# A change to a kernel

A Trainium2 kernel in Tile. Each change is traced through the code before it is run; then its result is given, and at the end why.

## The inputs

From the reference program:

~~~python
D_MODEL = 1024
BATCH = 1
SEQ = 1024
DEPTH = 1
MIX_WIDTH = D_MODEL
HG_WIDTH = MIX_WIDTH // 2
HG_HEAD_DIM = 128
HG_HEADS = HG_WIDTH // HG_HEAD_DIM
GL_WIDTH = MIX_WIDTH - HG_WIDTH
GL_HEADS = 4
GL_DV = GL_WIDTH // GL_HEADS
GL_DK = GL_DV // 2
GL_QK = GL_HEADS * GL_DK
GATE_RANK = 16
GATE_TAU = 16.0
CHUNK = 16
N_GROUPS = 8
EXPERTS_PER_GROUP = 8
N_EXPERTS = N_GROUPS * EXPERTS_PER_GROUP
TOP_K = 2
D_EXPERT = D_MODEL // 2
MOE_BLOCK = 128
DEEPNORM_ALPHA = (2.0 * DEPTH) ** 0.25
DEEPNORM_BETA = (8.0 * DEPTH) ** -0.25
LN_EPS = 1e-5
IN_SPLITS = (HG_WIDTH, HG_WIDTH, HG_WIDTH, HG_WIDTH, GL_QK, GL_QK, GL_WIDTH, GATE_RANK, GL_WIDTH)
IN_COLS = sum(IN_SPLITS)
kernel_name = 'hymba_hgrn2_gla_hmoe_deepnorm'
_drawn_inputs = setup_inputs
def setup_inputs(seed: int = 0) -> dict:
    key = jax.random.key(seed)
    ks = jax.random.split(key, 20)
    L = DEPTH
    f32 = jnp.float32
    def nrm(k, shape, scale):
        return jax.random.normal(k, shape, f32) * scale
    col_scale = jnp.concatenate([jnp.full((n,), DEEPNORM_BETA if i in (2, 6) else 1.0, f32)
                                 for i, n in enumerate(IN_SPLITS)])
    return {
        'x': nrm(ks[0], (BATCH, SEQ, D_MODEL), 1.0),
        'w_in': nrm(ks[1], (L, D_MODEL, IN_COLS), D_MODEL ** -0.5) * col_scale,
        'w_a2': nrm(ks[2], (L, GATE_RANK, GL_QK), GATE_RANK ** -0.5),
        'b_a': nrm(ks[3], (L, GL_QK), 0.1),
        'lb_logits': nrm(ks[4], (L + 1, HG_WIDTH), 0.5),
        'norm_h': 1.0 + nrm(ks[5], (L, HG_WIDTH), 0.02),
        'norm_g': 1.0 + nrm(ks[6], (L, GL_WIDTH), 0.02),
        'w_out': nrm(ks[7], (L, MIX_WIDTH, D_MODEL), MIX_WIDTH ** -0.5 * DEEPNORM_BETA),
        'ln1_g': 1.0 + nrm(ks[8], (L, D_MODEL), 0.02),
        'ln1_b': nrm(ks[9], (L, D_MODEL), 0.02),
        'w_group_router': nrm(ks[10], (L, D_MODEL, N_GROUPS), D_MODEL ** -0.5),
        'w_expert_router': nrm(ks[11], (L, D_MODEL, N_EXPERTS), D_MODEL ** -0.5),
        'w_gate': nrm(ks[12], (L, N_EXPERTS, D_MODEL, D_EXPERT), D_MODEL ** -0.5 * DEEPNORM_BETA),
        'w_up': nrm(ks[13], (L, N_EXPERTS, D_MODEL, D_EXPERT), D_MODEL ** -0.5 * DEEPNORM_BETA),
        'w_down': nrm(ks[14], (L, N_EXPERTS, D_EXPERT, D_MODEL), D_EXPERT ** -0.5 * DEEPNORM_BETA),
        'ln2_g': 1.0 + nrm(ks[15], (L, D_MODEL), 0.02),
        'ln2_b': nrm(ks[16], (L, D_MODEL), 0.02),
    }
def setup_inputs(seed=0):
    import zlib
    import numpy as np
    out = dict(_drawn_inputs(seed))
    spreads = {}
    factors = {'w_a2': 2.684,
     'b_a': 6.441,
     'norm_h': 8.0,
     'norm_g': 8.0,
     'ln1_g': 2.947,
     'ln1_b': 2.803,
     'ln2_g': 2.863,
     'ln2_b': 2.858}
    for name, (base, spread) in spreads.items():
        noise = np.random.default_rng([zlib.crc32(name.encode()), seed]).standard_normal(out[name].shape)
        drawn = base * np.exp(spread * noise) if base else spread * noise
        out[name] = __import__('jax').numpy.asarray(drawn.astype(out[name].dtype))
    for name, factor in factors.items():
        out[name] = (out[name] * factor).astype(out[name].dtype)
    return out
~~~

## The kernel

This version passes the check below. Parts that the changes do not touch are left out, as marked.

~~~python
from contextlib import ExitStack
import numpy as np
import concourse.bass as bass
import concourse.tile as tile
from concourse import mybir
from concourse._compat import with_exitstack
F32 = mybir.dt.float32
F32R = mybir.dt.float32r
BF = mybir.dt.bfloat16
I32 = mybir.dt.int32
AF = mybir.ActivationFunctionType
OP = mybir.AluOpType
AX = mybir.AxisListType
PSUM = bass.MemoryType.PSUM
T = 1024
D = 1024
NT = T // 128
KT = D // 128
NH = 8
NE = 64
FF = 512
CAP = 64
OVB = 128
NOV = 31
ALPHA = 2.0 ** 0.25
EPS = 1e-5
BIG = 4096.0
C_ID, C_TRI, C_SL64, C_SL128, C_TOK, C_TOKN, C_I8, C_BLK, C_MSK, NCONST = np.cumsum(
    [0, 128, 128, 64, 128, 8, 8, 8, 32, 160]).tolist()
def shape_constants():
# ... lines 31 to 43 left out
    c[:, C_BLK:C_BLK + 32] = np.arange(32)[None, :]
    return c
@with_exitstack
def mixer_moe_kernel(ctx: ExitStack, tc: tile.TileContext, x_in, xT_in, wf_in, wv_in, wvg_in, wa2_in,
# ... lines 48 to 50 left out
    V, S, G, PE = nc.vector, nc.scalar, nc.gpsimd, nc.tensor
    cpool = ctx.enter_context(tc.tile_pool(name="consts", bufs=1))
    voap = ctx.enter_context(tc.tile_pool(name="voa", bufs=1))
    dram = ctx.enter_context(tc.tile_pool(name="dram", bufs=1, space=bass.MemoryType.DRAM))
    cst = cpool.tile([128, C_MSK], F32, name="cst")
    cols = cpool.tile([128, 18], F32, name="cols")
    ident = cst[:, C_ID:C_ID + 128]
    VOA = voap.tile([128, NT, NH, 128], F32, name="VOA")
    x1d = dram.tile([T, D], F32, name="x1d")
    lb = cpool.tile([128, 4], F32, name="lb")
    oml = cpool.tile([128, 4], F32, name="oml")
    def rstd_of(pool, var, n, nm, between=lambda: None):
        ve = pool.tile([128, n], F32, name=nm + "ve")
        V.tensor_scalar(ve, var, EPS, None, op0=OP.add)
        y = pool.tile([128, n], F32, name=nm + "y")
        t = pool.tile([128, n], F32, name=nm + "t")
        V.tensor_scalar(t.bitcast(I32), ve.bitcast(I32), 1, None, op0=OP.logical_shift_right)
        V.tensor_scalar(y.bitcast(I32), t.bitcast(I32), -1.0, float(0x5F3759DF), op0=OP.mult, op1=OP.add)
        for _ in range(3):
# ... lines 70 to 74 left out
            between()
        return y
    xpool = tc.alloc_tile_pool(name="xT", bufs=1, side="right")
    xh = xpool.tile([128, KT, T], F32R, name="xh")
    xl = xpool.tile([128, KT, T], F32R, name="xl")
    psA = ExitStack()
    ps_proj = psA.enter_context(tc.tile_pool(name="ps_proj", bufs=2, space=PSUM))
    ps_tr = psA.enter_context(tc.tile_pool(name="ps_tr", bufs=2, space=PSUM))
    ps_sc = psA.enter_context(tc.tile_pool(name="ps_sc", bufs=2, space=PSUM))
    ps_ou = psA.enter_context(tc.tile_pool(name="ps_ou", bufs=2, space=PSUM))
    gl = ExitStack()
    mc = gl.enter_context(tc.tile_pool(name="mixc", bufs=1))
    wa2 = mc.tile([128, 256], F32, name="wa2")
    mskf = mc.tile([128, 160], F32, name="mskf")
    mski = mc.tile([128, 160], I32, name="mski")
    gaT = mc.tile([128, 256], F32, name="gaT")
    with tc.tile_pool(name="wv", bufs=2) as wvp, tc.tile_pool(name="xraw", bufs=3) as xrp:
        def load_x(q):
            ts = slice(q * 128, (q + 1) * 128)
            xr = xrp.tile([128, KT, 128], F32, name="xr")
            nc.sync.dma_start(xr, xT_in[q])
            S.copy(xh[:, :, ts], xr)
            V.tensor_tensor(xl[:, :, ts], xr, xh[:, :, ts], OP.subtract)
        def load_wv(b, parts):
            n = 272 if b == 3 else 256
            src = wvg_in if b == 3 else wv_in[b]
            raw = wvp.tile([128, KT, n], F32, name="wvr", padded_shape=[128, KT, 272])
            hi = wvp.tile([128, KT, n], F32R, name="wvh", padded_shape=[128, KT, 272])
            lo = wvp.tile([128, KT, n], F32R, name="wvl", padded_shape=[128, KT, 272])
            for i in range(parts):
                ks = slice(i * KT // parts, (i + 1) * KT // parts)
                S.dma_start(raw[:, ks], src[:, ks])
            for i in range(parts):
                ks = slice(i * KT // parts, (i + 1) * KT // parts)
                S.copy(hi[:, ks], raw[:, ks])
                V.tensor_tensor(lo[:, ks], raw[:, ks], hi[:, ks], OP.subtract)
            return n, hi, lo
        load_x(0)
        wv0 = load_wv(0, 4)
        for q in range(1, 8):
            load_x(q)
            if q == 2:
                nc.sync.dma_start(cst, const_in[:, :C_MSK])
                nc.sync.dma_start(mskf, const_in[:, C_MSK:])
                nc.sync.dma_start(cols, cols_in)
                nc.sync.dma_start(wa2, wa2_in)
        V.tensor_copy(mski, mskf)
        sm = wvp.tile([128, 4], F32, name="sm", bufs=1)
        e0 = wvp.tile([128, 4], F32, name="e0", bufs=1)
        e1 = wvp.tile([128, 4], F32, name="e1", bufs=1)
        V.tensor_tensor(sm, cols[:, 0:4], cols[:, 4:8], OP.max)
        V.tensor_tensor(e0, cols[:, 0:4], sm, OP.subtract)
        V.tensor_tensor(e1, cols[:, 4:8], sm, OP.subtract)
        S.activation(e0, e0, AF.Exp)
        S.activation(e1, e1, AF.Exp)
        V.tensor_tensor(e1, e0, e1, OP.add)
        V.reciprocal(e1, e1)
        V.tensor_tensor(lb, e0, e1, OP.mult)
        V.tensor_scalar(oml, lb, -1.0, 1.0, op0=OP.mult, op1=OP.add)
        for b in range(4):
            n, hi, lo = wv0 if b == 0 else load_wv(b, 1)
            gps = ps_tr.tile([16, 512], F32, name="trp") if b == 3 else None
            for t in range(NT):
                ps = ps_proj.tile([128, 512], F32, name="pp")
                ts = slice(t * 128, (t + 1) * 128)
                for k in range(KT):
                    PE.matmul(ps[:, :n], xh[:, k, ts], hi[:, k], start=(k == 0), stop=False)
                    PE.matmul(ps[:, :n], xh[:, k, ts], lo[:, k], start=False, stop=False)
                    PE.matmul(ps[:, :n], xl[:, k, ts], hi[:, k], start=False, stop=(k == KT - 1))
                nc.any.tensor_copy(VOA[:, t, 2 * b:2 * b + 2].rearrange("p h d -> p (h d)"), ps[:, :256])
                if b == 3:
                    ga = xrp.tile([128, 16], F32, name="ga")
                    S.copy(ga, ps[:, 256:272])
                    q = t % 4
                    PE.transpose(gps[:, q * 128:(q + 1) * 128], ga, ident)
                    if q == 3:
                        for g in range(2):
                            r = 64 * (t // 4) + 32 * g
                            S.copy(gaT[r:r + 16], gps[:, g * 256:g * 256 + 256])
                        if t == 3:
                            gps = ps_tr.tile([16, 512], F32, name="trp")
    pers = gl.enter_context(tc.tile_pool(name="pers", bufs=1))
    g1 = gl.enter_context(tc.tile_pool(name="gla1", bufs=1))
    g2 = gl.enter_context(tc.tile_pool(name="gla2", bufs=2))
    small = gl.enter_context(tc.tile_pool(name="small", bufs=2))
    wst = tc.alloc_tile_pool(name="wst", bufs=2, side="right")
    Kb = [pers.tile([128, T], F32, name=f"Kb{i}") for i in range(2)]
    Qb = [pers.tile([128, T], F32, name=f"Qb{i}") for i in range(2)]
    Ab = [pers.tile([128, NT, 128], F32, name=f"Ab{i}") for i in range(2)]
    Sg = [pers.tile([128, 256], F32, name=f"Sg{i}") for i in range(2)]
    for t_ in Kb + Qb + Ab + Sg:
        G.memset(t_, 0.0)
    def project(blk, evac):
        raw = wst.tile([128, KT, 128], F32, name="wr")
        nc.sync.dma_start(raw, wf_in[blk])
        hi = wst.tile([128, KT, 128], F32R, name="wh")
        lo = wst.tile([128, KT, 128], F32R, name="wl")
        S.copy(hi, raw)
        V.tensor_tensor(lo, raw, hi, OP.subtract)
        for n in range(2):
            ps = ps_proj.tile([128, 512], F32, name="pp")
            ts = slice(n * 512, (n + 1) * 512)
            for k in range(KT):
                PE.matmul(ps, hi[:, k], xh[:, k, ts], start=(k == 0), stop=False)
                PE.matmul(ps, hi[:, k], xl[:, k, ts], start=False, stop=False)
                PE.matmul(ps, lo[:, k], xh[:, k, ts], start=False, stop=(k == KT - 1))
            evac(ps, ts)
    ones = pers.tile([128, 128], F32, name="ones")
    G.memset(ones, 1.0)
    flip = [0]
    def gla(h0, nh, q, k, lg, P, sc):
        dk = 128 // nh
        W = nh * 128
        Pc = P.rearrange("p (c i) -> p c i", i=128)
        QI = g1.tile([128, T], F32, name="QI")
        S.activation(QI, P, AF.Exp, scale=sc)
        gdec = small.tile([128, NT], F32, name="gdec")
        V.tensor_copy(gdec, QI.rearrange("p (c i) -> p c i", i=128)[:, :, 127])
        V.tensor_tensor(QI, q, QI, OP.mult)
        d = g2.tile([128, T], F32, name="d")
        G.tensor_tensor(d.rearrange("p (c i) -> p c i", i=128), Pc[:, :, 127:128].to_broadcast([128, NT, 128]),
                        Pc, OP.subtract)
        S.activation(d, d, AF.Exp, scale=sc)
        V.tensor_tensor(d, k, d, OP.mult)
        KLt = g1.tile([128, NT, 128], F32, name="KLt")
        for half in range(2):
            tp = ps_tr.tile([128, 4, 128], F32, name="trp")
            for i in range(4):
                c = half * 4 + i
                PE.transpose(tp[:, i], d[:, c * 128:(c + 1) * 128], ident)
            S.copy(KLt[:, half * 4:half * 4 + 4], tp)
        acc = [g2.tile([128, NT, 32], F32, name="acc") for _ in range(nh)]
        A = Ab
        def masked(hh, sps, li, first):
            if first:
                V.tensor_tensor(acc[hh], sps, mskf[:, None, 32 * li:32 * li + 32].to_broadcast([128, NT, 32]), OP.mult)
            else:
                V.copy_predicated(acc[hh], mski[:, None, 32 * li:32 * li + 32].to_broadcast([128, NT, 32]), sps)
        def level(li, h):
            Kt, Qt = Kb[flip[0]], Qb[flip[0]]
            flip[0] ^= 1
            v4 = lambda a: a.rearrange("p (b two h) -> p b two h", two=2, h=max(h, 1))
            Kv, Qv, qv, kv, Pv = v4(Kt), v4(Qt), v4(q), v4(k), v4(P)
            if li == 0:
                lo_ = lg.rearrange("p (b two) -> p b two", two=2)[:, :, 1]
                e = g2.tile([128, T], F32, name="d")
                ep, em = e[:, :512], e[:, 512:]
                S.activation(ep, lo_, AF.Exp, scale=0.5 * sc)
                S.activation(em, lo_, AF.Exp, scale=-0.5 * sc)
                V.tensor_tensor(Qv[:, :, 0, 0], qv[:, :, 0, 0], em, OP.mult)
                V.tensor_tensor(Qv[:, :, 1, 0], qv[:, :, 1, 0], ep, OP.mult)
                V.tensor_tensor(Kv[:, :, 0, 0], kv[:, :, 0, 0], ep, OP.mult)
                V.tensor_tensor(Kv[:, :, 1, 0], kv[:, :, 1, 0], em, OP.mult)
            else:
                nb = T // (2 * h)
                e = g2.tile([128, T], F32, name="d")
                ev = v4(e)
                ref = Pv[:, :, 0, h - 1:h].to_broadcast([128, nb, h])
                G.tensor_tensor(ev[:, :, 0], ref, Pv[:, :, 0], OP.subtract)
                G.tensor_tensor(ev[:, :, 1], Pv[:, :, 1], ref, OP.subtract)
                S.activation(e, e, AF.Exp, scale=sc)
                V.tensor_tensor(Kv[:, :, 0], kv[:, :, 0], ev[:, :, 0], OP.mult)
                V.tensor_tensor(Qv[:, :, 1], qv[:, :, 1], ev[:, :, 1], OP.mult)
            return Kt, Qt
        small_levels = [(0, 1), (1, 2), (2, 4), (3, 8), (4, 16)]
        for li, h in small_levels:
            Kt, Qt = level(li, h)
            for hh in range(nh):
                r = slice(hh * dk, (hh + 1) * dk)
                sp = ps_sc.tile([128, NT, 32], F32, name="sc")
                for c in range(NT):
                    for j in range(4):
                        o = c * 128 + 32 * j
                        PE.matmul(sp[32 * j:32 * j + 32, c], Kt[r, o:o + 32], Qt[r, o:o + 32], start=True, stop=True)
                masked(hh, sp, li, li == 0)
        for hh in range(nh):
            for j in range(4):
                ps_ = slice(32 * j, 32 * j + 32)
                G.tensor_copy(A[hh][ps_, :, 32 * j:32 * j + 32], acc[hh][ps_])
        Kt, Qt = level(5, 32)
        for hh in range(nh):
            r = slice(hh * dk, (hh + 1) * dk)
            sp = ps_sc.tile([128, 4, 32], F32, name="sc")
            for c in range(NT):
                for b in range(2):
                    o = c * 128 + 64 * b
                    u = 64 * b + 32 * (c % 2)
                    PE.matmul(sp[u:u + 32, c // 2], Kt[r, o:o + 32], Qt[r, o + 32:o + 64], start=True, stop=True)
            for b in range(2):
                for e in range(2):
                    S.copy(A[hh][64 * b:64 * b + 32, e::2, 64 * b + 32:64 * b + 64],
                           sp[64 * b + 32 * e:64 * b + 32 * e + 32])
        Kt, Qt = level(6, 64)
        for hh in range(nh):
            r = slice(hh * dk, (hh + 1) * dk)
            sp = ps_sc.tile([128, 4, 64], F32, name="sc")
            for c in range(NT):
                o = c * 128
                u = 64 * (c % 2)
                PE.matmul(sp[u:u + 64, c // 2], Kt[r, o:o + 64], Qt[r, o + 64:o + 128], start=True, stop=True)
            for e in range(2):
                S.copy(A[hh][0:64, e::2, 64:128], sp[64 * e:64 * e + 64])
        osb = [g2.tile([128, NT, 128], F32, name="osb") for _ in range(nh)]
        ssq = [small.tile([128, NT], F32, name="ssq") for _ in range(nh)]
        Sp = None
        for c in range(NT):
            cs = slice(c * 128, (c + 1) * 128)
            op = ps_ou.tile([128, W], F32, name="ou")
            if c:
                PE.matmul(op, QI[:, cs], Sp, start=True, stop=False)
            for hh in range(nh):
                PE.matmul(op[:, hh * 128:(hh + 1) * 128], A[hh][:, c], VOA[:, c, h0 + hh], start=(c == 0),
                          stop=(c == 0 or hh == nh - 1))
            if c < NT - 1:
                up = ps_ou.tile([128, 128], F32, name="ou")
                for hh in range(nh):
                    r = slice(hh * dk, (hh + 1) * dk)
                    PE.matmul(up[r], KLt[:, c, r], VOA[:, c, h0 + hh], start=True, stop=True)
                gcol = gdec[:, c:c + 1]
                Sn = Sg[c % 2] if nh == 2 else small.tile([128, 128], F32, name="S")
                for hh in range(nh):
                    r = slice(hh * dk, (hh + 1) * dk)
                    w = slice(hh * 128, (hh + 1) * 128)
                    if c == 0:
                        V.tensor_copy(Sn[r, w], up[r])
                    else:
                        V.scalar_tensor_tensor(Sn[r, w], Sp[r, w], gcol[r], up[r], op0=OP.mult, op1=OP.add)
                Sp = Sn
            for hh in range(nh):
                w = slice(hh * 128, (hh + 1) * 128)
                junk = small.tile([128, 128], BF, name="junk")
                S.activation(junk, op[:, w], AF.Square, accum_out=ssq[hh][:, c:c + 1])
                V.tensor_copy(osb[hh][:, c], op[:, w])
        for hh in range(nh):
            V.tensor_scalar(ssq[hh], ssq[hh], 1.0 / 128, None, op0=OP.mult)
            rs = rstd_of(small, ssq[hh], NT, "n")
            V.tensor_tensor(osb[hh], osb[hh], rs[:, :, None].to_broadcast([128, NT, 128]), OP.mult)
            gain = cols[:, 10 + h0 + hh:11 + h0 + hh]
            for half in range(2):
                tp = ps_tr.tile([128, 4, 128], F32, name="trp")
                for i in range(4):
                    PE.transpose(tp[:, i], osb[hh][:, half * 4 + i], ident)
                V.tensor_scalar(VOA[:, half * 4:half * 4 + 4, h0 + hh], tp, gain, None, op0=OP.mult)
    def head_hg(h):
        k = g2.tile([128, T], F32, name="k")
        project(2 * h, lambda ps, ts: S.activation(k[:, ts], ps, AF.Sigmoid))
        q = g2.tile([128, T], F32, name="q")
        project(2 * h + 1, lambda ps, ts: S.mul(q[:, ts], ps, 128.0 ** -0.5))
        lg = g1.tile([128, T], F32, name="lg")
        P = g1.tile([128, T], F32, name="P")
        V.tensor_scalar(k, k, oml[:, h:h + 1], lb[:, h:h + 1], op0=OP.mult, op1=OP.add)
        S.activation(lg, k, AF.Ln)
        V.tensor_scalar(k, k, -1.0, 1.0, op0=OP.mult, op1=OP.add)
        scan(P, lg)
        gla(h, 1, q, k, lg, P, 1.0)
    def scan(P, lg):
        for c in range(NT):
            cs = slice(c * 128, (c + 1) * 128)
            V.tensor_tensor_scan(P[:, cs], ones, lg[:, cs], 0.0, OP.mult, OP.add)
    def pair_gl(p):
        lg = g1.tile([128, T], F32, name="lg")
        P = g1.tile([128, T], F32, name="P")
        ba = cols[:, 8 + p:9 + p]
        e = g2.tile([128, T], F32, name="d")
        for n in range(4):
            ts = slice(n * 256, (n + 1) * 256)
            zp = ps_proj.tile([128, 256], F32, name="pp")
            r = slice(32 * n, 32 * n + 16)
            PE.matmul(zp, wa2[r, p * 128:(p + 1) * 128], gaT[r], start=True, stop=True)
            S.activation(e[:, ts], zp, AF.Abs, bias=ba)
            V.tensor_scalar(lg[:, ts], zp, ba, 0.0, op0=OP.add, op1=OP.min)
        S.activation(e, e, AF.Exp, scale=-1.0)
        S.activation(e, e, AF.Ln, bias=1.0)
        G.tensor_tensor(lg, lg, e, OP.subtract)
        scan(P, lg)
        k = g2.tile([128, T], F32, name="k")
        project(8 + 2 * p, lambda ps, ts: nc.any.tensor_copy(k[:, ts], ps))
        q = g2.tile([128, T], F32, name="q")
        project(9 + 2 * p, lambda ps, ts: S.mul(q[:, ts], ps, 64.0 ** -0.5))
        gla(4 + 2 * p, 2, q, k, lg, P, 1.0 / 16.0)
    def gate(h):
        def evac(ps, ts):
            gs = wst.tile([128, 4, 128], F32, name="gs")
            S.activation(gs.rearrange("p a b -> p (a b)"), ps, AF.Silu)
            o = VOA[:, ts.start // 128:ts.stop // 128, h]
            V.tensor_tensor(o, o, gs, OP.mult)
        project(12 + h, evac)
# ... lines 362 to 372 left out
    tb = ctx.enter_context(tc.tile_pool(name="tables", bufs=1, reuse_waits="tile"))
    rank = tb.tile([128, NT, 2], F32, name="rank")
    gatev = tb.tile([128, NT, 2], F32, name="gatev")
    oh12 = tb.tile([128, 2, NT, NE], BF, name="oh12")
    oh1, oh2 = oh12[:, 0], oh12[:, 1]
    msum = tb.tile([128, NE], F32, name="msum")
    trib = tb.tile([128, 128], BF, name="trib")
    oneb = tb.tile([128, 128], BF, name="oneb")
# ... lines 381 to 383 left out
    iot = tb.tile([128, T], mybir.dt.float16, name="iot")
    G.iota(iot, pattern=[[1, T]], base=1, channel_multiplier=0, allow_small_or_imprecise_dtypes=True)
    gidx = tb.tile([128, NE // 2], I32, name="gidx")
    tokf = tb.tile([128, NE // 2], F32, name="tokf")
    gcol = tb.tile([128, NE // 2], F32, name="gcol")
    b1 = ExitStack()
    woh, wol = {}, {}
    def load_wout(k, raws, w):
        for c in range(0, D, w):
            cs = slice(c, c + w)
            raw = raws.tile([128, w], F32, name="r", bufs=3 if w == D else None)
            nc.sync.dma_start(raw, wout_in[k * 128:(k + 1) * 128, cs])
            S.copy(woh[k][:, cs], raw)
            V.tensor_tensor(wol[k][:, cs], raw, woh[k][:, cs], OP.subtract)
    def wout_tiles(pool, ks):
        for k in ks:
            woh[k] = pool.tile([128, D], F32R, name=f"woh{k}", bufs=1)
            wol[k] = pool.tile([128, D], F32R, name=f"wol{k}", bufs=1)
    wout_tiles(b1.enter_context(tc.tile_pool(name="woa", bufs=1, reuse_waits="tile")), range(7))
    ohp = b1.enter_context(tc.tile_pool(name="ohp", bufs=2, reuse_waits="tile"))
    def split(t, half):
        ot = VOA[:, t, 4 * half:4 * half + 4].rearrange("p h d -> p (h d)")
        oh = ohp.tile([128, 512], F32R, name="oh")
        ol = ohp.tile([128, 512], F32R, name="ol")
        S.copy(oh, ot)
        G.tensor_tensor(ol, ot, oh, OP.subtract)
        return oh, ol
    with tc.tile_pool(name="wor", bufs=4, reuse_waits="tile") as wor:
        for k in range(7):
# ... lines 413 to 417 left out
    psA.close()
    wst.release()
    xpool.release()
    W1N, W2N = 4, 4
    rp = b1.enter_context(tc.tile_pool(name="rp", bufs=2, reuse_waits="tile"))
    sp2 = b1.enter_context(tc.tile_pool(name="sp2", bufs=2, reuse_waits="tile"))
    lnb = rp.tile([128, 2, D], F32, name="lnb", bufs=1)
    wr = rp.tile([128, KT, 72], F32, name="wr", bufs=1)
    wout_tiles(rp, [7])
    load_wout(7, rp, D)
    for i in range(2):
        S.dma_start(lnb[:, i], ln_in[i:i + 1].to_broadcast([128, D]))
    S.dma_start(wr, wr_in)
    w1p = ctx.enter_context(tc.tile_pool(name="w1", bufs=W1N, side="right", reuse_waits="tile"))
    units = []
    for e in range(0, NE, 2):
        units += [(wg_in, e), (wg_in, e + 1), (wu_in, e), (wu_in, e + 1), (wd_in, e), (wd_in, e + 1)]
    NU = 6 * npair
    utile = {}
    w2p = None
    def load_unit(i):
        d = None
        if i >= NU:
            return
        src, e = units[i]
        r = i % (W1N + W2N)
        pool = w1p if r < W1N else w2p
        if src is wd_in:
            t = pool.tile([128, 4, D], F32, name="w1u" if r < W1N else "w2u")
# ... lines 447 to 449 left out
            elif i == NU - 1:
                for n in range(2):
                    for t_, s_ in (utile[i - 1], (t, sv)):
                        d = nc.sync.dma_start(t_[:, :, n * 512:(n + 1) * 512], s_[:, :, n * 512:(n + 1) * 512])
                utile[i - 1] = utile[i - 1][0]
            else:
                t = (t, sv)
        else:
            t = pool.tile([128, KT, FF], F32, name="w1u" if r < W1N else "w2u")
            d = nc.sync.dma_start(t, src[e].rearrange("(p c) n -> p c n", c=KT))
        utile[i] = t
        return d
    psB = ExitStack()
    ps_h = psB.enter_context(tc.tile_pool(name="ps_h", bufs=4, space=PSUM))
    ps_xt = psB.enter_context(tc.tile_pool(name="ps_xt", bufs=2, space=PSUM))
    ps_l = psB.enter_context(tc.tile_pool(name="ps_l", bufs=1, space=PSUM))
    ps_t = psB.enter_context(tc.tile_pool(name="ps_t", bufs=1, space=PSUM))
    tabp = ps_t.tile([128, NE], F32, name="tabp")
    def after(a, b, reason):
        tc.add_manual_dep(a.ins, b.ins.name,
                          mybir.DependencyInfo(mybir.DependencyClass.Sync, mybir.DependencyReason.DATA), reason=reason)
    def router(t):
        lt = lgt.pop(t)
        el = lt[:, 8:72].rearrange("p (g e) -> p g e", g=8)
        tl = lambda n, w, d=F32: sp2.tile([128, w], d, name=n)
# ... lines 475 to 480 left out
        V.tensor_scalar(og, i8, gf, None, op0=OP.is_equal)
        gs = tl("gs", 8)
        gz = tl("gz", 1)
        V.tensor_scalar(gs, lt[:, 0:8], gm[:, 0:1], None, op0=OP.subtract)
        S.activation(gs, gs, AF.Exp, accum_out=gz)
        sel = sp2.tile([128, 8, 8], F32, name="sel")
        V.tensor_tensor(sel, el, og[:, :, None].to_broadcast([128, 8, 8]), OP.mult)
        es = tl("es", 8)
        V.tensor_reduce(es, sel.rearrange("p g e -> p e g"), AX.X, OP.add)
        em, ei, ef = tl("em", 8), tl("ei", 8, mybir.dt.uint32), tl("ef", 2)
        V.max(em, es)
        V.max_index(ei, em, es)
        V.tensor_copy(ef, ei[:, 0:2])
        V.tensor_scalar(es, es, em[:, 0:1], None, op0=OP.subtract)
        ez = tl("ez", 1)
        S.activation(es, es, AF.Exp, accum_out=ez)
        p2 = tl("p2", 2)
        V.tensor_scalar(p2, em[:, 0:2], em[:, 0:1], None, op0=OP.subtract)
        S.activation(p2, p2, AF.Exp)
        V.reciprocal(ez, ez)
        V.reciprocal(gz, gz)
        V.tensor_scalar(p2, p2, ez, None, op0=OP.mult)
        ps = tl("ps", 1)
        V.tensor_tensor(ps, p2[:, 0:1], p2[:, 1:2], OP.add)
        V.reciprocal(ps, ps)
        V.tensor_scalar(gatev[:, t], p2, gz, ps, op0=OP.mult, op1=OP.mult)
        m = sp2.tile([128, NE], BF, name="m", bufs=3)
        for j, oh in enumerate((oh1, oh2)):
            oe = tl("oe", 8)
            V.tensor_scalar(oe, i8, ef[:, j:j + 1], None, op0=OP.is_equal)
            V.tensor_tensor(oh[:, t].rearrange("p (g e) -> p g e", g=8), og[:, :, None].to_broadcast([128, 8, 8]),
                            oe[:, None, :].to_broadcast([128, 8, 8]), OP.mult)
        V.tensor_tensor(m, oh1[:, t], oh2[:, t], OP.add)
        msb = sp2.tile([128, NE], BF, name="msb", bufs=3)
# ... lines 515 to 517 left out
    def places(t):
        m, msb = mt.pop(t)
        R = ps_l.tile([128, NE], F32, name="lp")
        PE.matmul(R, trib, m, start=True, stop=False)
        PE.matmul(R, oneb, msb, start=False, stop=True)
        for j, oh in enumerate((oh1, oh2)):
            jk = sp2.tile([128, NE], F32, name="jk")
            V.scalar_tensor_tensor(jk, oh[:, t], 1.0, R, op0=OP.mult, op1=OP.mult, accum_out=rank[:, t, j:j + 1])
            so = sp2.tile([128, CAP], F32, name="so")
            V.tensor_scalar(so, cst[:, C_SL64:C_SL64 + 64], rank[:, t, j:j + 1], None, op0=OP.is_equal)
            rhs = sp2.tile([128, 2, 2, 32], F32, name="rhs")
# ... lines 529 to 535 left out
    def load_res(t):
        rt[t] = rp.tile([128, D], F32, name="r", bufs=3)
        return S.dma_start(rt[t], x_in[t * 128:(t + 1) * 128])
    def w_out(t, half, ohl):
        oh, ol = ohl
        if half == 0:
            hpt[t] = [ps_h.tile([128, 512], F32, name="hp") for _ in range(2)]
        for n in range(2):
            ns = slice(n * 512, (n + 1) * 512)
            hp = hpt[t][n]
            for k in range(4 * half, 4 * half + 4):
                ks = slice((k % 4) * 128, (k % 4) * 128 + 128)
                PE.matmul(hp, oh[:, ks], woh[k][:, ns], start=(k == 0), stop=False)
                PE.matmul(hp, oh[:, ks], wol[k][:, ns], start=False, stop=False)
                PE.matmul(hp, ol[:, ks], woh[k][:, ns], start=False, stop=(k == KT - 1))
    def norm1(t):
        r, hp = rt[t], hpt.pop(t)
        st = sp2.tile([128, 2, 6], F32, name="st")
# ... lines 554 to 557 left out
        mv = sp2.tile([128, 2], F32, name="mv")
# ... lines 559 to 565 left out
    def logits(t):
        r = rt[t]
        tps = []
        for half in range(2):
            tp = ps_xt.tile([128, 4, 128], F32, name="xtp")
# ... lines 571 to 574 left out
        lp = ps_l.tile([128, 72], F32, name="lp")
        for half in range(2):
            xt = rp.tile([128, 4, 128], F32, name="xt", bufs=2)
# ... lines 578 to 581 left out
        lgt[t] = sp2.tile([128, 72], F32, name="lg", bufs=3)
        V.tensor_copy(lgt[t], lp)
        S.mul(VOA[:, t].rearrange("p h d -> p (h d)"), rt.pop(t), ALPHA)
    def load_first_units(ld):
        for i in range(W1N):
            after(load_unit(i), ld, "the first rows of x go before weights that are needed later")
# ... lines 588 to 590 left out
    for half in range(2):
# ... lines 592 to 615 left out
    ps_g = mp.enter_context(tc.tile_pool(name="ps_g", bufs=2, space=PSUM))
    ps_y = mp.enter_context(tc.tile_pool(name="ps_y", bufs=2, space=PSUM))
    ps_x = mp.enter_context(tc.tile_pool(name="ps_x", bufs=2, space=PSUM))
    ps_c = mp.enter_context(tc.tile_pool(name="ps_c", bufs=2, space=PSUM))
    w2p = ctx.enter_context(tc.tile_pool(name="w2", bufs=W2N, reuse_waits="tile"))
    m1 = ctx.enter_context(tc.tile_pool(name="m1", bufs=1, reuse_waits="tile"))
    xgs = [m1.tile([128, D], F32, name=f"xg{i}") for i in range(2)]
    for xg in xgs:
        G.memset(xg, 0.0)
    mw = ctx.enter_context(tc.tile_pool(name="mw", bufs=2, reuse_waits="tile"))
    mw1 = ctx.enter_context(tc.tile_pool(name="mw1", bufs=1, reuse_waits="tile"))
    for i in range(W1N, W1N + W2N):
        load_unit(i)
    def gather(dst, idx):
        return G.indirect_dma_start(out=dst, out_offset=None, in_=x1d,
                             in_offset=bass.IndirectOffsetOnAxis(ap=idx, axis=0),
                             bounds_check=T - 1, oob_is_err=False)
    def selector(col, pool, name):
        s_ = pool.tile([128, T], F32R, name=name)
        V.tensor_scalar(s_, iot, col, None, op0=OP.is_equal)
        return s_
    def transposed(src):
        xt = mw.tile([128, KT, 128], F32, name="xt", bufs=2)
        sv = src.rearrange("p (k c) -> p c k", c=KT)
        for half in range(2):
            tp = ps_x.tile([128, 4, 128], F32, name="tp")
            for i in range(4):
                PE.transpose(tp[:, i], sv[:, half * 4 + i], ident)
            S.copy(xt[:, half * 4:half * 4 + 4], tp)
        return xt
    def hidden(gp, up):
        sg = mw.tile([128, FF], F32, name="sg", bufs=1)
        S.activation(sg, gp, AF.Silu)
        V.tensor_tensor(sg, sg, up, OP.mult)
        hp = ps_x.tile([128, 4, 128], F32, name="tp")
        for c in range(4):
            PE.transpose(hp[:, c], sg[:, c * 128:(c + 1) * 128], ident)
        hT = mw.tile([128, 4, 128], F32, name="hT", bufs=1)
        S.copy(hT, hp)
        return hT
    def scaled(yps, n, gate_col, yh, yl):
        ns = slice(n * 512, (n + 1) * 512)
        S.mul(yh[:, ns], yps[n], gate_col)
        V.scalar_tensor_tensor(yl[:, ns], yps[n], gate_col, yh[:, ns], op0=OP.mult, op1=OP.subtract)
    def ffn_tail(gp, up, down_mm, gate_col, yh, yl):
        hT = hidden(gp, up)
        yps = [ps_y.tile([128, 512], F32, name="yp") for _ in range(2)]
        for n in range(2):
            for c in range(4):
                down_mm(yps, hT, n, c)
            scaled(yps, n, gate_col, yh, yl)
    def combine(selm, yh, yl):
        for i in range(2 * NT):
            t, n = divmod(i, 2)
            ns = slice(n * 512, (n + 1) * 512)
            cp = ps_y.tile([128, 512], F32, name="yp") if i % 4 > 1 else ps_c.tile([128, 512], F32, name="cp")
            ts = slice(t * 128, (t + 1) * 128)
            PE.matmul(cp, selm[:, ts], yh[:, ns], start=True, stop=False)
            PE.matmul(cp, selm[:, ts], yl[:, ns], start=False, stop=True)
            a = VOA[:, t].rearrange("p h d -> p (h d)")[:, ns]
            V.tensor_tensor(a, a, cp, OP.add)
    otok = m1.tile([128, 32], F32, name="otok")
    ogate = m1.tile([128, 32], F32, name="ogate")
    oidx = m1.tile([128, 32], I32, name="oidx")
    oexp = m1.tile([128, 32], I32, name="oexp")
    onum = m1.tile([128, 2], I32, name="onum")
    def overflow_tables():
        t1 = lambda n, w, d=F32: mw.tile([128, w], d, name=n, bufs=1)
        msb = t1("omsb", NE, BF)
        V.tensor_copy(msb, msum)
        cnt = ps_c.tile([128, NE], F32, name="cp")
        PE.matmul(cnt, oneb, msb, start=True, stop=True)
        nb, inc, st_ = t1("onb", NE), t1("oinc", NE), t1("ost", NE)
        V.tensor_scalar(nb, cnt, float(CAP), None, op0=OP.is_gt)
        for k in range(1, 8):
            V.scalar_tensor_tensor(nb, cnt, float(CAP + OVB * k), nb, op0=OP.is_gt, op1=OP.add)
        one = t1("oone", NE)
# ... lines 693 to 699 left out
        for q in range(2):
            cm = mw.tile([128, 16, NE], F32, name="xt", bufs=2)
# ... lines 702 to 712 left out
        for j, oh in enumerate((oh1, oh2)):
            pr = mw.tile([128, NT, NE], F32, name="sg", bufs=1)
# ... lines 715 to 717 left out
        V.tensor_scalar(fl, rk, float(CAP), None, op0=OP.is_ge)
        V.scalar_tensor_tensor(bk, bk, 1.0, fl, op0=OP.add, op1=OP.mult)
        V.tensor_scalar(bk, bk, -1.0, None, op0=OP.add)
        op_ = ps_c.tile([128, 64], F32, name="cp")
        for q in range(NT * 2):
            t, j = divmod(q, 2)
            so = mw.tile([128, OVB], F32, name="oso")
            V.tensor_scalar(so, cst[:, C_SL128:C_SL128 + OVB], sl[:, q:q + 1], None, op0=OP.is_equal)
            rhs = mw.tile([128, 2, 32], F32, name="orhs")
# ... lines 727 to 732 left out
        V.tensor_scalar(ex, otok, 0.0, BIG, op0=OP.is_equal, op1=OP.mult)
        V.scalar_tensor_tensor(oidx, otok, -1.0, ex, op0=OP.add, op1=OP.add)
    def overflow_blocks():
        nblk = nc.values_load(onum[0:1, 0:1], min_val=0, max_val=NOV,
                              skip_runtime_bounds_check_because="2048 assignments, more than 64 per such block")
        with tc.For_i(0, nblk) as i:
            ei = nc.values_load(oexp[0:1, bass.ds(i, 1)], engines=(mybir.EngineType.SP,), min_val=0, max_val=NE - 1,
                                skip_runtime_bounds_check_because="counts of compares with 63 experts' ends")
            oi = mw.tile([128, 1], I32, name="oi", bufs=1)
            oc = mw.tile([128, 2], F32, name="oc", bufs=1)
# ... lines 743 to 745 left out
            xo = w2p.tile([128, D], F32, name="w2u")
# ... lines 747 to 750 left out
            gp = ps_g.tile([128, FF], F32, name="gu")
            up = ps_g.tile([128, FF], F32, name="gu")
            for src, dst in ((wg_in, gp), (wu_in, up)):
                wv_ = src[bass.ds(ei, 1)].rearrange("e (p c) n -> p (e c) n", c=KT)
                for c in range(0, KT, 2):
                    wt = mw.tile([128, 2, FF], F32, name="xt", bufs=2)
# ... lines 757 to 760 left out
            def down_o(yps, hT, n, c):
                wt = mw.tile([128, D], F32, name="xt", bufs=2)
                ns = slice(n * 512, (n + 1) * 512)
                nc.sync.dma_start(wt[:, ns], wd_[:, c, ns])
                PE.matmul(yps[n], hT[:, c], wt[:, ns], start=(c == 0), stop=(c == 3))
            yo = [w1p.tile([128, D], F32R, name="w1u") for _ in range(2)]
            ffn_tail(gp, up, down_o, oc[:, 1:2], *yo)
            combine(selm, *yo)
    acc = VOA.rearrange("p t h d -> p t (h d)")
    lo, hi = slice(0, 512), slice(512, D)
    def load_ln2(w):
        for i in range(2):
            S.dma_start(w[:, i], ln_in[2 + i:3 + i].to_broadcast([128, D]))
    def scales(mv, nm="z", between=lambda: None):
        rs = rstd_of(mw, mv[:, :, 1], 2, nm, between)
        nb_ = mw.tile([128, 2], F32, name=nm + "nb")
        V.scalar_tensor_tensor(nb_, mv[:, :, 0], -1.0, rs, op0=OP.mult, op1=OP.mult)
        return rs, nb_
    lastp = npair - 1
    late = (31,)
    trow = {f: m1.tile([128, 128], F32, name=f"trow{f}") for f in late}
    TPP = 2
    PG = {31: 20}
    accg = {f: [m1.tile([128, 512], F32, name=f"accg{f}{n}") for n in range(2)] for f in late[:-1]}
    def slot_rows(f, i):
        if i == 0:
            if f == lastp:
                accg[f] = [m1.tile([128, 512], F32, name="accg2"), oh12.rearrange("p j t e -> p (j t e)").bitcast(F32)]
            w = mw.tile([128, FF], F32, name="sg", bufs=1)
            V.memset(w[:, 0:128], 1.0)
            V.tensor_scalar(w[:, 128:256], ident, tokf[:, f:f + 1], None, op0=OP.mult)
            tp = ps_c.tile([128, 128], F32, name="cp")
            PE.matmul(tp, w[:, 0:128], w[:, 128:256], start=True, stop=True)
            V.tensor_copy(trow[f], tp)
        gps = [ps_c.tile([128, 512], F32, name="cp") for _ in range(2)]
        for t in range(TPP * i, TPP * i + TPP):
            so = mw.tile([128, 128], F32, name="oso")
# ... lines 798 to 805 left out
    def same_token(f, p):
        m = mw.tile([128, 128], F32R, name="same")
        done = (p - PG[f]) * TPP
        if done < NT:
            r = mw.tile([128, 128], F32, name="oso")
            V.tensor_scalar(r, trow[f], 128.0 * done, None, op0=OP.is_le)
            V.scalar_tensor_tensor(m, trow[f], tokf[:, p:p + 1], r, op0=OP.is_equal, op1=OP.mult)
        else:
            V.tensor_scalar(m, trow[f], tokf[:, p:p + 1], None, op0=OP.is_equal)
        return m
    def add_slots(f, p, yh, yl):
        m = same_token(f, p)
        for n in range(2):
            ns = slice(n * 512, (n + 1) * 512)
            cp = ps_c.tile([128, 512], F32, name="cp")
            PE.matmul(cp, m, yh[:, ns], start=True, stop=False)
            PE.matmul(cp, m, yl[:, ns], start=False, stop=True)
            V.tensor_tensor(accg[f][n], accg[f][n], cp, OP.add)
    def normed(o, src, rs, nb_, w, CS):
        for n in range(2):
            S.activation(o[:, n * 512:(n + 1) * 512], src[n], AF.Identity, bias=nb_, scale=rs)
        for E, cs in ((V, slice(0, CS)), (G, slice(CS, D))):
            E.tensor_tensor(o[:, cs], o[:, cs], w[:, 0, cs], OP.mult)
            E.tensor_tensor(o[:, cs], o[:, cs], w[:, 1, cs], OP.add)
    def norm_tokens(w, tiles):
        d = []
        for tt in range(0, NT, 2):
            mv = mw.tile([128, 2, 2], F32, name="mv")
            for u in range(2):
                st = mw.tile([128, 2, 6], F32, name="st")
# ... lines 836 to 845 left out
    def last_rows(f, yh, yl, w, z, pool, name):
        m = same_token(f, lastp)
        st = mw.tile([128, 2, 6], F32, name="lst")
        zps = []
        for n in range(2):
            ns = slice(n * 512, (n + 1) * 512)
            zp = pool.tile([128, 512], F32, name=name)
# ... lines 853 to 857 left out
        mv = mw.tile([128, 2, 2], F32, name="lmv")
# ... lines 859 to 865 left out
    for p in range(npair):
# ... lines 867 to 869 left out
        gp = ps_g.tile([128, FF], F32, name="gu")
        up = ps_g.tile([128, FF], F32, name="gu")
# ... lines 872 to 878 left out
        def down(yps, hT, n, c, p=p):
            for b in range(2):
                PE.matmul(yps[n][64 * b:64 * b + 64], hT[:, c, 64 * b:64 * b + 64],
                          utile[6 * p + 4 + b][:, c, n * 512:(n + 1) * 512], start=(c == 0), stop=(c == 3))
        if p == lastp:
            fa, fb, fc = [w1p.tile([128, 4, D], F32, name="w1u") for _ in range(3)]
            load_ln2(fa)
        if p > late[0]:
            ylast = w1p.tile([128, 2, D], F32R, name="w1u")
            yh, yl = ylast[:, 0], ylast[:, 1]
        else:
            yh, yl = [mw1.tile([128, D], F32R, name=n_) for n_ in ("yh", "yl")]
# ... lines 891 to 903 left out
    def out_tiles(fa, fb, fc):
        return [fa[:, 2], fa[:, 3], fb[:, 0], fb[:, 1], fb[:, 2], fb[:, 3], fc[:, 0], fc[:, 1]]
    z = {f: mw.tile([128, D], F32, name="xt", bufs=2) for f in late}
# ... lines 907 to 916 left out
    with tc.For_i(0, nfl):
        for f in late:
            combine(selector(tokf[:, f:f + 1], mw1, "sel"), *ys[f])
        fa, fb, fc = [w1p.tile([128, 4, D], F32, name="w1u") for _ in range(3)]
# ... lines 921 to 923 left out
_INS = ("x", "xT", "wf", "wv", "wvg", "wa2", "cols", "wout", "ln", "wr", "wg", "wu", "wd", "const")
# ... lines 925 to 954 left out
def kernel(**inputs):
# ... lines 956 to 960 left out
    for name in _INS:
        a = lay[name]
        arrays[f"in_{name}_dram"] = a
        args.append(nc.dram_tensor(f"in_{name}_dram", a.shape, mybir.dt.from_np(a.dtype), kind="ExternalInput").ap())
    args.append(nc.dram_tensor("out_0_dram", (T, D), F32, kind="ExternalOutput").ap())
# ... lines 966 to 970 left out
~~~

## The check

Each version is built for the chip and then run in the instruction-level simulator with its race detector on. The run must end, and the outputs must be finite and agree with the reference within bounds. A version can fail by a data race, a semaphore race, a deadlock, NaN or inf, wrong values, a read of memory that it has not written, or a refusal by the build. The simulator fills memory that was never written with NaN and refuses most reads of bytes that still belong to an earlier tile. Tile gives a tile its slot at its first write; tiles of one tag take their slots in the order in which the code first writes them, while other ready work may be reordered; a deadlock over slots is found when the kernel is built.

## Change 1, to the kernel above

~~~diff
--- before.py
+++ after.py
@@ -159,10 +159,11 @@
     small = gl.enter_context(tc.tile_pool(name="small", bufs=2))
     wst = tc.alloc_tile_pool(name="wst", bufs=2, side="right")
     Kb = [pers.tile([128, T], F32, name=f"Kb{i}") for i in range(2)]
+    K2 = [pers.tile([128, NT * 4, 2, 32], F32, name=f"K2{i}") for i in range(2)]
     Qb = [pers.tile([128, T], F32, name=f"Qb{i}") for i in range(2)]
     Ab = [pers.tile([128, NT, 128], F32, name=f"Ab{i}") for i in range(2)]
     Sg = [pers.tile([128, 256], F32, name=f"Sg{i}") for i in range(2)]
-    for t_ in Kb + Qb + Ab + Sg:
+    for t_ in Kb + K2 + Qb + Ab + Sg:
         G.memset(t_, 0.0)
     def project(blk, evac):
         raw = wst.tile([128, KT, 128], F32, name="wr")
@@ -203,28 +204,53 @@
                 c = half * 4 + i
                 PE.transpose(tp[:, i], d[:, c * 128:(c + 1) * 128], ident)
             S.copy(KLt[:, half * 4:half * 4 + 4], tp)
-        acc = [g2.tile([128, NT, 32], F32, name="acc") for _ in range(nh)]
         A = Ab
-        def masked(hh, sps, li, first):
+        nq = 4 if nh == 1 else 2
+        acc = g2.tile([128, NT, 4 // nq, 32], F32, name="acc", padded_shape=[128, NT, 2, 32])
+        def masked(sps, li, first):
+            m = slice(32 * li, 32 * li + 32)
+            a, s_ = acc.rearrange("p c u t -> p (c u) t"), sps.rearrange("p c u t -> p (c u) t")
+            shape = [128, NT * 4 // nq, 32]
             if first:
-                V.tensor_tensor(acc[hh], sps, mskf[:, None, 32 * li:32 * li + 32].to_broadcast([128, NT, 32]), OP.mult)
+                V.tensor_tensor(a, s_, mskf[:, None, m].to_broadcast(shape), OP.mult)
             else:
-                V.copy_predicated(acc[hh], mski[:, None, 32 * li:32 * li + 32].to_broadcast([128, NT, 32]), sps)
+                V.copy_predicated(a, mski[:, None, m].to_broadcast(shape), s_)
         def level(li, h):
-            Kt, Qt = Kb[flip[0]], Qb[flip[0]]
+            Kt, Qt = (Kb if nh == 1 else K2)[flip[0]], Qb[flip[0]]
             flip[0] ^= 1
             v4 = lambda a: a.rearrange("p (b two h) -> p b two h", two=2, h=max(h, 1))
-            Kv, Qv, qv, kv, Pv = v4(Kt), v4(Qt), v4(q), v4(k), v4(P)
+            Qv, qv, kv, Pv = v4(Qt), v4(q), v4(k), v4(P)
+            def keys(half, e):
+                if nh == 1:
+                    V.tensor_tensor(v4(Kt)[:, :, half], kv[:, :, half], e, OP.mult)
+                    return
+                for hh in range(nh):
+                    r = slice(hh * dk, (hh + 1) * dk)
+                    if h <= 16:
+                        n = 16 // h
+                        o = Kt[r, :, hh].rearrange("p b (n two h) -> p b n two h", two=2, h=h)[:, :, :, half]
+                        i0 = kv[r, :, half].rearrange("p (b n) h -> p b n h", n=n)
+                        i1 = e[r].rearrange("p (b n) h -> p b n h", n=n)
+                    else:
+                        n = h // 32
+                        o = Kt[r, :, hh].rearrange("p (b two n) h -> p b two n h", two=2, n=n)[:, :, half]
+                        i0 = kv[r, :, half].rearrange("p b (n h) -> p b n h", n=n)
+                        i1 = e[r].rearrange("p b (n h) -> p b n h", n=n)
+                    if h == 1:
+                        o, i0, i1 = o[..., 0], i0[..., 0], i1[..., 0]
+                    if h == 32:
+                        o, i0, i1 = o[:, :, 0], i0[:, :, 0], i1[:, :, 0]
+                    V.tensor_tensor(o, i0, i1, OP.mult)
             if li == 0:
                 lo_ = lg.rearrange("p (b two) -> p b two", two=2)[:, :, 1]
                 e = g2.tile([128, T], F32, name="d")
-                ep, em = e[:, :512], e[:, 512:]
-                S.activation(ep, lo_, AF.Exp, scale=0.5 * sc)
-                S.activation(em, lo_, AF.Exp, scale=-0.5 * sc)
-                V.tensor_tensor(Qv[:, :, 0, 0], qv[:, :, 0, 0], em, OP.mult)
-                V.tensor_tensor(Qv[:, :, 1, 0], qv[:, :, 1, 0], ep, OP.mult)
-                V.tensor_tensor(Kv[:, :, 0, 0], kv[:, :, 0, 0], ep, OP.mult)
-                V.tensor_tensor(Kv[:, :, 1, 0], kv[:, :, 1, 0], em, OP.mult)
+                ep, em = e[:, :512, None], e[:, 512:, None]
+                S.activation(ep[:, :, 0], lo_, AF.Exp, scale=0.5 * sc)
+                S.activation(em[:, :, 0], lo_, AF.Exp, scale=-0.5 * sc)
+                V.tensor_tensor(Qv[:, :, 0], qv[:, :, 0], em, OP.mult)
+                V.tensor_tensor(Qv[:, :, 1], qv[:, :, 1], ep, OP.mult)
+                keys(0, ep)
+                keys(1, em)
             else:
                 nb = T // (2 * h)
                 e = g2.tile([128, T], F32, name="d")
@@ -233,47 +259,67 @@
                 G.tensor_tensor(ev[:, :, 0], ref, Pv[:, :, 0], OP.subtract)
                 G.tensor_tensor(ev[:, :, 1], Pv[:, :, 1], ref, OP.subtract)
                 S.activation(e, e, AF.Exp, scale=sc)
-                V.tensor_tensor(Kv[:, :, 0], kv[:, :, 0], ev[:, :, 0], OP.mult)
+                keys(0, ev[:, :, 0])
                 V.tensor_tensor(Qv[:, :, 1], qv[:, :, 1], ev[:, :, 1], OP.mult)
             return Kt, Qt
         small_levels = [(0, 1), (1, 2), (2, 4), (3, 8), (4, 16)]
         for li, h in small_levels:
             Kt, Qt = level(li, h)
-            for hh in range(nh):
-                r = slice(hh * dk, (hh + 1) * dk)
-                sp = ps_sc.tile([128, NT, 32], F32, name="sc")
-                for c in range(NT):
-                    for j in range(4):
-                        o = c * 128 + 32 * j
-                        PE.matmul(sp[32 * j:32 * j + 32, c], Kt[r, o:o + 32], Qt[r, o:o + 32], start=True, stop=True)
-                masked(hh, sp, li, li == 0)
+            sp = ps_sc.tile([128, NT, 4 // nq, 32], F32, name="sc")
+            for c in range(NT):
+                for j in (0, 1, 2, 3) if nh == 1 else (0, 2, 1, 3):
+                    o = c * 128 + 32 * j
+                    if nh == 1:
+                        PE.matmul(sp[32 * j:32 * j + 32, c, 0], Kt[:, o:o + 32], Qt[:, o:o + 32], start=True, stop=True)
+                    else:
+                        u = 64 * (j // 2)
+                        PE.matmul(sp[u:u + 64, c, j % 2], Kt[:, o // 32].rearrange("p h s -> p (h s)"), Qt[:, o:o + 32],
+                                  start=True, stop=True)
+            masked(sp, li, li == 0)
         for hh in range(nh):
             for j in range(4):
-                ps_ = slice(32 * j, 32 * j + 32)
-                G.tensor_copy(A[hh][ps_, :, 32 * j:32 * j + 32], acc[hh][ps_])
+                d_ = slice(32 * j, 32 * j + 32)
+                u = 32 * j if nh == 1 else 64 * (j // 2) + 32 * hh
+                (G.tensor_copy if u == 32 * j else S.copy)(A[hh][d_, :, d_], acc[u:u + 32, :, j % (4 // nq)])
         Kt, Qt = level(5, 32)
-        for hh in range(nh):
-            r = slice(hh * dk, (hh + 1) * dk)
+        if nh == 1:
             sp = ps_sc.tile([128, 4, 32], F32, name="sc")
             for c in range(NT):
                 for b in range(2):
                     o = c * 128 + 64 * b
                     u = 64 * b + 32 * (c % 2)
-                    PE.matmul(sp[u:u + 32, c // 2], Kt[r, o:o + 32], Qt[r, o + 32:o + 64], start=True, stop=True)
+                    PE.matmul(sp[u:u + 32, c // 2], Kt[:, o:o + 32], Qt[:, o + 32:o + 64], start=True, stop=True)
             for b in range(2):
                 for e in range(2):
-                    S.copy(A[hh][64 * b:64 * b + 32, e::2, 64 * b + 32:64 * b + 64],
+                    S.copy(A[0][64 * b:64 * b + 32, e::2, 64 * b + 32:64 * b + 64],
                            sp[64 * b + 32 * e:64 * b + 32 * e + 32])
+        else:
+            sp = ps_sc.tile([128, NT, 32], F32, name="sc")
+            for c in range(NT):
+                for b in range(2):
+                    o = c * 128 + 64 * b
+                    PE.matmul(sp[64 * b:64 * b + 64, c], Kt[:, o // 32].rearrange("p h s -> p (h s)"),
+                              Qt[:, o + 32:o + 64], start=True, stop=True)
+            for hh in range(nh):
+                for b in range(2):
+                    S.copy(A[hh][64 * b:64 * b + 32, :, 64 * b + 32:64 * b + 64],
+                           sp[64 * b + 32 * hh:64 * b + 32 * hh + 32])
         Kt, Qt = level(6, 64)
-        for hh in range(nh):
-            r = slice(hh * dk, (hh + 1) * dk)
+        if nh == 1:
             sp = ps_sc.tile([128, 4, 64], F32, name="sc")
             for c in range(NT):
                 o = c * 128
                 u = 64 * (c % 2)
-                PE.matmul(sp[u:u + 64, c // 2], Kt[r, o:o + 64], Qt[r, o + 64:o + 128], start=True, stop=True)
+                PE.matmul(sp[u:u + 64, c // 2], Kt[:, o:o + 64], Qt[:, o + 64:o + 128], start=True, stop=True)
             for e in range(2):
-                S.copy(A[hh][0:64, e::2, 64:128], sp[64 * e:64 * e + 64])
+                S.copy(A[0][0:64, e::2, 64:128], sp[64 * e:64 * e + 64])
+        else:
+            sp = ps_sc.tile([128, NT, 64], F32, name="sc")
+            for c in range(NT):
+                PE.matmul(sp[:, c], Kt[:, 4 * c:4 * c + 2].rearrange("p b h s -> p h b s"),
+                          Qt[:, c * 128 + 64:c * 128 + 128], start=True, stop=True)
+            for hh in range(nh):
+                S.copy(A[hh][0:64, :, 64:128], sp[64 * hh:64 * hh + 64])
         osb = [g2.tile([128, NT, 128], F32, name="osb") for _ in range(nh)]
         ssq = [small.tile([128, NT], F32, name="ssq") for _ in range(nh)]
         Sp = None
~~~

### Trace

1. The diff, hunk by hunk.
   - `pers` gains `K20` and `K21`, each `[128, NT * 4, 2, 32]` F32. Both join the GpSimd memset loop.
   - `acc` (pool `g2`, bufs=2) becomes one tile per `gla` call, with `padded_shape=[128, NT, 2, 32]`. `masked` flattens `(c u)`.
   - `level` picks `K2` for nh=2, and `keys` writes head `hh` on its own partitions into `[r, :, hh]`.
   - Level 0 reshapes `ep` and `em` with a trailing unit axis.
   - The small-level matmuls use one `sc` tile `[128, NT, 4 // nq, 32]`, with 64-column stationaries for nh=2.
   - The copies of `acc` into `A` move between GpSimd and ScalarE.
   - Levels 5 and 6 split by nh, and the nh=2 arms use `[128, NT, 32]` and `[128, NT, 64]` tiles.

2. Added SBUF. One K2 tile is 32 * 2 * 32 * 4 = 8192 bytes per partition. The two have separate names in a bufs=1 pool, so they take 16384 bytes. The `acc` tag goes from 8 * 32 * 4 = 1024 to 8 * 2 * 32 * 4 = 2048 bytes, and two slots add 2048. Total growth is 18432 bytes, which calls for the full sum.

3. Which pools are live together? `xpool` (right side) is released only after `psA.close()` and `wst.release()`, late in the file. `wst` is allocated on the same side. `pers`, `gla1`, `gla2`, `small` and `mixc` are all entered into the `gl` stack. `cpool` and `voap` belong to `ctx`. The `wv` and `xraw` pools close before `pers` opens. While `project` runs it reads `xh`, `xl` and the `wst` tiles, and the `g2` tiles `k` and `q` receive its results. All of these regions therefore stand at once.

4. The sum in bytes per partition, without the change:
   - `consts`: cst 504 * 4 = 2016, cols 72 padded to 96, lb and oml 32 each, giving 2176.
   - `voa`: 8 * 8 * 128 * 4 = 32768.
   - `mixc`: wa2 1024, mskf 640, mski 640, gaT 1024, giving 3328.
   - `pers`: Kb 8192, Qb 8192, Ab 8192, Sg 2048, ones 512, giving 27136.
   - `gla1`: QI, KLt, lg, P at 4096 each, giving 16384.
   - `gla2`: d, osb, k, q at 4096 and acc at 1024, twice, giving 34816.
   - `small`: S 512, junk 256, gdec, ssq, nve, ny, nt at 32 each, twice, giving 1856. `rstd_of` is partly left out, so another small tag may exist.
   - `wst`: wr, wh, wl at 4096 and gs 2048, twice, giving 28672.
   - `xT`: two tiles of 8 * 1024 * 4 = 32768, giving 65536.
   
   Running total: 34944, 38272, 65408, 81792, 116608, 118464, 147136, 212672.

5. The limit. The Trainium skill's SBUF page gives 224 KiB active per partition on trn2, less 16 KiB of descriptor scratch, leaving about 208 KiB (about 212,800 bytes). The passing kernel at 212672 is just inside, which agrees with the fact that it builds. With the change the sum is 212672 + 18432 = 231104. That is about 18,300 above the limit. It is also above the whole physical 224 KiB = 229376 bytes, by 1728, so even a builder that reserved no scratch could not place it.

6. Could the total be overstated? F32R tiles are four bytes per element. Kb is still used by nh=1 heads, and its allocation line remains. No removed line frees a persistent tile. The removed second `acc` tile of nh=2 shared its tag's two slots, so its removal gives no space back in a bufs=2 pool. `gs` is a `wst` tag written by `gate`, which goes through `project` and so needs `xh`. Left-out lines between `gate` and the tables pool cannot shrink pools already opened. The overflow stands.

7. PSUM. The `sc` tag's largest tile for nh=2 is 8 * 2 * 32 * 4 = 2048 bytes, one bank, and level 6's `[128, 8, 64]` is also 2048. Four pools with two banks each fill eight, unchanged.

8. Do foreign-head entries contaminate scores? For block `o // 32` the stationary is `[128, 2, 32]`. Columns of head 0 hold keys on partitions 0-63 and zero on 64-127, and head 1 the reverse. The zeros come from `G.memset`, and `keys` only writes `Kt[r, :, hh]` with matching `r`. The contraction over 128 rows thus keeps the heads apart.

9. Index trips in `keys`. For h=1, n=16: `o` has 32 blocks by 16, and `i0` has 512 split as (32, 16). For h=16, n=1: (32, 1, 16) on each side. For h=32, n=1: b=16, half 0 selects blocks 0, 2, up to 30, and level 5 reads `o // 32 = 4c + 2b`, all even. For h=64, n=2: b=8, half 0 selects blocks 4c and 4c+1, exactly those level 6 reads. Free dimensions stay at three or fewer.

10. Output rows. Small levels for nh=2: j=1 goes to u=0, column slot 1, and head 1 occupies rows 32-63. The copy reads `acc[64 * (j // 2) + 32 * hh]` at slot `j % 2`, matching. Level 6 orders columns `h b s`, so head 1 lies in rows 64-127, as `sp[64 * hh:...]` expects. For j=0, hh=1 the source rows 32-63 move to 0-31 on ScalarE, 32 rows from aligned starts. Each matmul is start and stop alone, so cleared written-bits harm no partial sum.

11. Stale halves of K2 in small levels are zeros or finite earlier products, and `copy_predicated` selects by mask as before. No value fault appears in the printed lines.

12. Weighing. The arithmetic and layouts hold, while per-partition SBUF demand in the mixer phase reaches 231104 bytes against about 212,800. That is certain on every schedule and is met at allocation, before any simulation. The forecast is a refusal by the build for lack of space.

Verdict before the run: the build refuses it (chance of passing: 3 in 100).

### Result

The version was refused by the build.

~~~text
AssertionError: matmul: the stationary operand (lhsT) lowers to [[2048, 128], [32, 2], [64, 2], [1, 32]], which must be a [K, M] pattern with exactly one free dimension (got 4 dims including the partition dim); slice or rearrange lhsT so its free dims merge (the compiler back end: "RHS AP can only have one free dimension")
  line 1013, in kernel: mixer_moe_kernel(tc, *args)
  line 415, in mixer_moe_kernel: pair_gl(0)
  line 400, in pair_gl: gla(4 + 2 * p, 2, q, k, lg, P, 1.0 / 16.0)
  line 319, in gla: PE.matmul(sp[:, c], Kt[:, 4 * c:4 * c + 2].rearrange("p b h s -> p h b s"),
~~~

## Trying a fix

The refused stationary is level 6's for nh=2, in `pair_gl(0)`. The message's steps 32, 64 and 1 are head, block and key: `"p b h s -> p h b s"` puts head before block, so 32 then 64 cannot merge into one free dimension. The diff's level-6 arm set it off; the `"p (h s)"` stationaries merge. In memory order `(b h s)` the 128 columns are contiguous, but key rows then land at 64 * b + 32 * hh, so the copies must follow. A repair must also supply space, since step 5's sum, 231104 against about 212,800 bytes, still stands. One 8192-byte tile can hold both `Kb` halves or the whole K2, with the foreign head's entries zeroed again before each pair, and `acc` can keep one slot.

~~~diff
--- before.py
+++ after.py
@@ -159,10 +159,11 @@
     small = gl.enter_context(tc.tile_pool(name="small", bufs=2))
     wst = tc.alloc_tile_pool(name="wst", bufs=2, side="right")
-    Kb = [pers.tile([128, T], F32, name=f"Kb{i}") for i in range(2)]
-    K2 = [pers.tile([128, NT * 4, 2, 32], F32, name=f"K2{i}") for i in range(2)]
+    KK = pers.tile([128, 2 * T], F32, name="KK")
+    Kb = [KK[:, i * T:(i + 1) * T] for i in range(2)]
+    K2 = KK.rearrange("p (b h s) -> p b h s", h=2, s=32)
     Qb = [pers.tile([128, T], F32, name=f"Qb{i}") for i in range(2)]
     Ab = [pers.tile([128, NT, 128], F32, name=f"Ab{i}") for i in range(2)]
     Sg = [pers.tile([128, 256], F32, name=f"Sg{i}") for i in range(2)]
-    for t_ in Kb + K2 + Qb + Ab + Sg:
+    for t_ in [KK] + Qb + Ab + Sg:
         G.memset(t_, 0.0)
     def project(blk, evac):
@@ -207,5 +208,8 @@
         A = Ab
         nq = 4 if nh == 1 else 2
-        acc = g2.tile([128, NT, 4 // nq, 32], F32, name="acc", padded_shape=[128, NT, 2, 32])
+        acc = g2.tile([128, NT, 4 // nq, 32], F32, name="acc", bufs=1, padded_shape=[128, NT, 2, 32])
+        if nh == 2:
+            for hh in range(nh):
+                G.memset(K2[hh * dk:(hh + 1) * dk, :, 1 - hh], 0.0)
         def masked(sps, li, first):
             m = slice(32 * li, 32 * li + 32)
@@ -217,5 +221,5 @@
                 V.copy_predicated(a, mski[:, None, m].to_broadcast(shape), s_)
         def level(li, h):
-            Kt, Qt = (Kb if nh == 1 else K2)[flip[0]], Qb[flip[0]]
+            Kt, Qt = Kb[flip[0]] if nh == 1 else K2, Qb[flip[0]]
             flip[0] ^= 1
             v4 = lambda a: a.rearrange("p (b two h) -> p b two h", two=2, h=max(h, 1))
@@ -317,8 +321,9 @@
             sp = ps_sc.tile([128, NT, 64], F32, name="sc")
             for c in range(NT):
-                PE.matmul(sp[:, c], Kt[:, 4 * c:4 * c + 2].rearrange("p b h s -> p h b s"),
+                PE.matmul(sp[:, c], Kt[:, 4 * c:4 * c + 2].rearrange("p b h s -> p (b h s)"),
                           Qt[:, c * 128 + 64:c * 128 + 128], start=True, stop=True)
             for hh in range(nh):
-                S.copy(A[hh][0:64, :, 64:128], sp[64 * hh:64 * hh + 64])
+                for b in range(2):
+                    S.copy(A[hh][32 * b:32 * b + 32, :, 64:128], sp[64 * b + 32 * hh:64 * b + 32 * hh + 32])
         osb = [g2.tile([128, NT, 128], F32, name="osb") for _ in range(nh)]
         ssq = [small.tile([128, NT], F32, name="ssq") for _ in range(nh)]
~~~

The level-6 stationary becomes one run of 128 elements, and each 32-row copy takes its own block and head. `KK` takes the 8192 bytes that `Kb` had, and one `acc` slot of 2048 equals two of 1024, so the sum returns to the passing 212672. Successive nh=2 levels now share one key tile, so they wait on each other's matmuls, which Tile orders. The remaining risks are the region tracking of views in `KK` and the nh=1 arms, not yet built. Chance of passing: 84 in 100.

The patched version passed the check.

The run confirms the level 6 patch as a cure, in the simulator and not on a chip. The space hunks were not tested alone, so an overflow without them is not proven by a run. They give up the second K2 tile, so the key writes of one nh=2 level wait for the matmuls of the level before, and the second `acc` slot for both values of nh. In the forecast, "the nh=1 arms, not yet built" was a guess at the left-out calls: the message does not show it.

## Why change 1 failed

Two neighbouring free dims, each of count above one, merge only when the outer step equals the inner step times the inner count. With head before block, neither pair does: 32 is not 64 * 2, and 64 is not 1 * 32. The rule that lhsT takes one free dimension comes from the message. Before the change the stationary was a plain slice, `Kt[r, o:o + 64]`, one run that needed no merging.

On a chip. The build refuses this version, so no program exists and nothing reaches a chip.

The trace in hindsight. The verdict was right, but its cause was not the reported one: step 5 decided on SBUF space, while the build stopped on the level 6 lhsT.

Step 12 is false in "The arithmetic and layouts hold": that lhsT has three free dims where one is allowed. Step 9 counted free dims for `keys`, and step 10 accepted "h b s" without testing the operand.

The sums recount: 212672 before, 231104 after, against about 212,800. They rest partly on left-out `rstd_of` lines. No run confirms the overflow, since the patched version returns to 212672 and the unpatched sizes never got past the operand.

To carry over. When a change feeds a matmul a rearranged multi-dimensional stationary slice, write out its steps and counts and check that the free dims merge into one; a column order that swaps two adjacent axes of count above one does not.
